# A change to a kernel

A Trainium2 kernel in Tile. Each change is traced through the code before it is run; then its result is given, and at the end why.

## The inputs

From the reference program:

~~~python
D_MODEL = 1024
BATCH = 1
SEQ = 1024
DEPTH = 2
DEC_BATCH = 8
DEC_SEQ = 4
PAST_LEN = 2048
PAGE_SIZE = 128
N_EVEN = (DEPTH + 1) // 2
N_ODD = DEPTH // 2
A_HEADS = 4
A_QK_DIM = 64
A_V_DIM = 2 * A_QK_DIM
A_Q_W = A_HEADS * 2 * A_QK_DIM
A_V_W = A_HEADS * A_V_DIM
B_CH = 512
CONV_W = 31
EVEN_IN = 2 * A_Q_W + A_V_W + 2 * B_CH
EVEN_MIX = A_V_W + B_CH
C_WIDTH = D_MODEL
GROUP_CH = 16
N_GROUPS = C_WIDTH // GROUP_CH
STATE_P = 64
D_FF = 4 * D_MODEL
Q_BLOCK = 128
RMS_EPS = 1e-6
SUBLN_EPS = 1e-5
LN_EPS = 1e-5
DT_MIN = 1e-3
DT_MAX = 1e-1
kernel_name = "hybrid_diffattn_conformer_s5_step"
_first_inputs = setup_inputs
_narrow_inputs = setup_inputs
~~~

The reference program's inputs, by name, type and shape:

~~~text
x_prompt: float32 [1, 1024, 1024]
x_sample: float32 [8, 4, 1024]
cache_k: float32 [1, 160, 128, 4, 2, 64]
cache_v: float32 [1, 160, 128, 4, 128]
page_table: int32 [8, 16]
state_conv: float32 [1, 8, 30, 512]
state_ssm_re: float32 [1, 8, 64, 64]
state_ssm_im: float32 [1, 8, 64, 64]
g_mix_pre: float32 [2, 1024]
g_mix_post: float32 [2, 1024]
g_ffn_pre: float32 [2, 1024]
g_ffn_post: float32 [2, 1024]
w_in_even: float32 [1, 1024, 2560]
lambda_qk: float32 [1, 4, 64]
subln_g: float32 [1, 128]
conv_w: float32 [1, 31, 512]
conv_b: float32 [1, 512]
conv_ln_g: float32 [1, 512]
conv_ln_b: float32 [1, 512]
w_out_even: float32 [1, 1024, 1024]
w_in_odd: float32 [1, 1024, 1024]
ssm_a_re: float32 [1, 64, 64]
ssm_a_im: float32 [1, 64, 64]
ssm_b_re: float32 [1, 64, 64, 16]
ssm_b_im: float32 [1, 64, 64, 16]
ssm_c_re: float32 [1, 64, 16, 64]
ssm_c_im: float32 [1, 64, 16, 64]
ssm_d: float32 [1, 1024]
ssm_log_dt: float32 [1, 64]
w_gate_odd: float32 [1, 1024, 1024]
w_out_odd: float32 [1, 1024, 1024]
w_ffn_up: float32 [2, 1024, 4096]
w_ffn_down: float32 [2, 4096, 1024]
~~~

## The kernel

This version passes the check below. Parts that the changes do not touch are left out, as marked.

~~~python
import math
from contextlib import ExitStack
import concourse.bass as bass
import concourse.tile as tile
from concourse import mybir
from concourse._compat import with_exitstack
F32 = mybir.dt.float32
F32R = mybir.dt.float32r
BF16 = mybir.dt.bfloat16
I32 = mybir.dt.int32
AF = mybir.ActivationFunctionType
ALU = mybir.AluOpType
AX = mybir.AxisListType
P = 128
D = 1024
KT = D // P
NP = 1024
NS = 32
T = NP + NS
CH = 352
NCH = T // CH
# ... lines 22 to 30 left out
def chunk(c):
    return slice(c * CH, (c + 1) * CH)
def blocks(c):
    out = []
    t = c * CH
    while t < (c + 1) * CH:
        lim = min((c + 1) * CH, NP if t < NP else T)
        n = min(P, lim - t)
        out.append((t, n))
        t += n
    return out
class Step:
    def __init__(self, ctx, tc, a, o):
# ... lines 44 to 47 left out
        self.dram = ctx.enter_context(tc.tile_pool(name="dram", bufs=1, space=bass.MemoryType.DRAM))
# ... lines 49 to 53 left out
        st = ExitStack()
# ... lines 55 to 60 left out
    def S(self, name, dt=F32):
        return self.slabs.tile([P, T], dt, tag="slab", name=self.nm(name))
    def H(self, name, dt=F32):
        return self.half.tile([P, CH], dt, tag="h", bufs=NH, name=self.nm(name))
    def PS(self, name, dt=F32):
        return self.ps.tile([P, 512], dt, tag="ps", name=self.nm(name))
    def C(self, shape, name, dt=F32):
        return self.cst.tile(shape, dt, tag=name, name=name)
    def V(self, n):
        if self.vn + n > T:
            self.vs, self.vn = self.S("keep"), 0
        v = self.vs[:, self.vn:self.vn + n]
        self.vn += n
        return v
    def dma(self, out, in_):
        i = self.nc.sync.dma_start(out, in_)
        self.tc.keep_in_program_order(i)
        self.last_dma = i.ins
        return i
    def bg_add(self, gen, rate):
        self.bg.append([gen, rate, 0.0])
# ... lines 82 to 95 left out
        self.ident = self.C([P, P], "ident")
        nc.gpsimd.memset(self.ident, 0.0)
        nc.gpsimd.affine_select(self.ident, self.ident, pattern=[[-1, P]], compare_op=ALU.not_equal,
                                fill=1.0, base=0, channel_multiplier=1)
        onef = self.S("onef")[:, :P]
        nc.gpsimd.memset(onef, 1.0)
        self.ones = self.C([P, P], "ones", F32R)
# ... lines 103 to 106 left out
        for _ in self.gains(["g_mix_pre"]):
            pass
    def gains(self, names):
        nc = self.nc
        rows = self.S("grow")[:, :P]
# ... lines 112 to 116 left out
        pt = self.PS("gt")
# ... lines 118 to 134 left out
        nc.scalar.activation(out, ssq, AF.Abs_reciprocal_sqrt, scale=1.0 / D, bias=self.eps)
        nc.scalar.activation(t, out, AF.Square, scale=math.sqrt(0.5 / D))
# ... lines 137 to 139 left out
        pt = self.PS("cs")
# ... lines 141 to 144 left out
    def wprep(self, src, k, m, eng=None):
        nc = self.nc
        n = k * m
        raw, lo = self.S("wraw"), self.S("wlo", F32R)
# ... lines 149 to 159 left out
    def block(self, w, ms, X, c, pt=None, ks=None):
        first = pt is None
# ... lines 162 to 165 left out
        ks = ks or range(nk)
# ... lines 167 to 171 left out
    def split(self, hi, lo, x, scale=None):
# ... lines 173 to 188 left out
    def x_factor(self, xs, c, r):
# ... lines 190 to 199 left out
        pt = self.PS("rb")
        for i, (xt, t, n) in enumerate(xs):
            dg = self.H("t")[:, :P]
# ... lines 203 to 207 left out
    def x_rows(self, xs, c, x, r):
        nc = self.nc
        X, res, gk, l = x
        for k0 in range(0, KT, 3):
            n3 = min(3, KT - k0)
            raw = self.S("xr")
# ... lines 214 to 282 left out
    def end(self, y, c, s, gk, l, h):
        nc, o = self.nc, self.o
        rows = [(i * P, min(P, CH - i * P)) for i in range((CH + P - 1) // P)]
# ... lines 286 to 306 left out
        pt = self.PS("cs")
# ... lines 308 to 331 left out
    def posts(self, y, product, us, gk, l, res, nxt, early=None):
        hs = [self.res_load(res, c) for c in range(NCH if nxt is None else 1)]
        h = hs.pop(0)
        gen, self.fins = iter(()), []
        for c in range(NCH):
# ... lines 337 to 353 left out
            gen = self.post(y, c, s, gk, l, h, nxt)
# ... lines 355 to 360 left out
        for _ in range(n):
# ... lines 362 to 436 left out
    def ffn_seq(self, G):
        seq, f = [], 0
# ... lines 439 to 458 left out
    def ffn(self, l, X, r, res, nxt, G, early=None):
        nc = self.nc
        seq = self.ffn_seq(G)
# ... lines 462 to 467 left out
        last = len(seq) - 4
# ... lines 469 to 489 left out
        for i, e in enumerate(seq[:last]):
# ... lines 491 to 496 left out
            else:
                f, g, j = e[1:]
                hs = [hid[f + i_] for i_ in range(g)]
# ... lines 500 to 518 left out
        hs = [hid[28 + i_] for i_ in range(4)]
# ... lines 520 to 527 left out
    def ffn_q(self, l, X, r, res, nxt, early=None, beside=None):
        nc = self.nc
        w, self.pre = self.pre, {}
        hd = self.dram.tile([32, P, T], F32, name=self.nm("hid"))
# ... lines 532 to 534 left out
        def raw(u):
# ... lines 536 to 540 left out
        def up(u, c):
            pt = self.block(w[u], slice(0, P), X, c)
            t1 = self.H("t")
            nc.vector.scalar_tensor_tensor(t1, pt, 0.0, r[:, chunk(c)], op0=ALU.max, op1=ALU.mult)
            if slot[1] == 3:
                slot[:] = self.S("hp"), 0
            h = slot[0][:, chunk(slot[1])]
            slot[1] += 1
            nc.scalar.activation(h, t1, AF.Square)
            self.dma(hd[u][:, chunk(c)], h)
# ... lines 551 to 555 left out
        for c in range(NCH):
            self.chunk_ready(c)
            if c == NCH - 1:
                raw(NB)
                steps = self.quads(raws[NB])
            for u in range(NB):
                up(u, c)
                if c == NCH - 1:
                    del w[u]
                    if u:
                        ops.append(next(steps))
# ... lines 567 to 569 left out
        for k in range(4):
            z = self.T[2][k][:, B:]
            self.split(X[k][0][:, B:], X[k][1][:, B:], z)
            self.T[2][k] = z = None
        both = lambda t: [(z[:, :B], z[:, B:]) for z in t]
        lo, hi = slice(0, B), slice(B, T)
        rhs = [[(h[:, lo], l_[:, lo]) for h, l_ in X[:4]], both(self.T[1]), [(h[:, lo], l_[:, lo]) for h, l_ in X[4:]],
               [(h[:, hi], l_[:, hi]) for h, l_ in X[:4]], both(self.T[0]), [(h[:, hi], l_[:, hi]) for h, l_ in X[4:]],
               both(self.T[3])]
        self.T = None
        hid, wd = {}, {}
        seq = [("d", 4 * f, 4, j) for f in range(8) for j in range(4)]
        def prep(i):
            if i < len(seq) and i not in wd:
                wd[i] = self.ffn_prep(l, seq[i])
        def hload(u):
            if u < 32 and u not in hid:
                z = self.S("hr")
                self.dma(z, hd[u])
# ... lines 589 to 598 left out
        first, more = True, None
        for u in range(NB, 32, 2):
# ... lines 601 to 604 left out
            else:
                raw(u + 2)
            nsteps = None
            for p in range(7):
                while len(ops) <= p:
                    ops.append(next(steps))
                wh, wl = ops[p]
                for x in range(2):
                    xs = slice(264 * x, 264 * x + 264)
                    pt = self.PS("mq")[:, :264]
# ... lines 615 to 617 left out
                    c0, c1 = slice(264 * x, 264 * x + 264), slice(B + 264 * x, B + 264 * x + 264)
# ... lines 619 to 635 left out
                if p == 5:
                    nc.vector.scalar_tensor_tensor(hu, hu, 0.0, r, op0=ALU.max, op1=ALU.mult)
                    nc.scalar.activation(hu, hu, AF.Square)
                    self.dma(hd[u], hu)
                if more is not None:
                    next(more, None)
                elif p >= 0:
                    if nsteps is None:
                        nsteps = self.quads(raws[u + 2])
                        raws.pop(u, None)
                    nxt_ops.append(next(nsteps))
            nc.vector.scalar_tensor_tensor(hv, hv, 0.0, r, op0=ALU.max, op1=ALU.mult)
            nc.scalar.activation(hv, hv, AF.Square)
            self.dma(hd[u + 1], hv)
# ... lines 650 to 658 left out
        last = len(seq) - 4
        for i, (_, f, g, j) in enumerate(seq[:last]):
            prep(i + 2)
            hload(f + 4 + j)
            hs = [hid[f + i_] for i_ in range(4)]
            for m in range(2):
# ... lines 665 to 667 left out
                for c in range(NCH):
                    pt = self.block(wd[i], slice(m * P, (m + 1) * P), hs, c)
                    yc = y[k][:, chunk(c)]
# ... lines 671 to 675 left out
            del wd[i]
            if j == 3:
                for i_ in range(4):
                    del hid[f + i_]
        for j in range(4):
            prep(last + j)
        self.drain()
        hs = [hid[28 + i_] for i_ in range(4)]
        if nxt is not None:
            nxt[0].extend((self.S("zh", F32R), self.S("zl", F32R)) for _ in range(KT))
        def product(c, s):
            for k in range(KT):
                pt = self.block(wd[last + k // 2], slice((k % 2) * P, (k % 2 + 1) * P), hs, c)
                yc = y[k][:, chunk(c)]
# ... lines 690 to 701 left out
    def gemm_post(self, w, Z, gk, l, res, nxt, early=None):
# ... lines 703 to 705 left out
        for m in range(4):
            prep(m + 2)
            y.append(self.S("y"))
            for c in range(NCH):
                pt = self.block(wt[m], slice(0, P), Z, c)
                nc.scalar.copy(y[m][:, chunk(c)], pt)
            del wt[m]
        prep(6)
        prep(7)
        for m in range(4, 8):
            y.append(self.S("y"))
        def product(c, s):
            for m in range(4):
                self.ysum(y[m], c, m, s)
            for m in range(4, 8):
                pt = self.block(wt[m], slice(0, P), Z, c)
                nc.scalar.copy(y[m][:, chunk(c)], pt)
# ... lines 723 to 736 stand in the diff
        lq = self.S("lq")[:, :256]
        nc.scalar.dma_start(lq, a["lambda_qk"][0:1].rearrange("o f d -> o (f d)").broadcast_to([P, 256]))
        st = self.S("cst")
        nc.scalar.dma_start(st[0:1, :P], a["subln_g"][0:1, :])
        nc.scalar.dma_start(st[1:5, :P], a["conv_b"][0].rearrange("(k p) -> k p", p=P))
# ... lines 742 to 745 left out
        self.pt_sb = self.C([1, P], "ptab", I32)
        nc.scalar.dma_start(self.pt_sb, a["page_table"].rearrange("(o b) n -> o (b n)", o=1))
        yield
        io = self.S("io")[:, :P].bitcast(I32)
        iop = self.C([P, 4], "iota_p", I32)
# ... lines 751 to 754 left out
        pb = self.C([P, 8], "pbits", I32)
# ... lines 756 to 761 left out
        nc.vector.scalar_tensor_tensor(pf[:, 5:6], pf[:, 2:3], 4.0, pf[:, 0:1], op0=ALU.mult, op1=ALU.add)
        self.nmask = []
        for g in range(2):
            m = self.V(NS)
            m2 = self.V(NS)
            nc.vector.tensor_scalar(m2, iof[:, :NS], -16.0 * g, None, op0=ALU.add)
# ... lines 768 to 770 left out
            nc.vector.tensor_scalar(m, m, -1.0, 1e30, op0=ALU.add, op1=ALU.mult)
            self.nmask.append(m)
# ... lines 773 to 776 left out
        self.cmask = self.V(64).bitcast(BF16)
        nc.vector.tensor_copy(self.cmask, cm)
        self.identb = self.V(64).bitcast(BF16)
        nc.vector.tensor_copy(self.identb, self.ident)
        lp = self.C([P, 8], "lam")
# ... lines 782 to 786 left out
        pt = self.PS("cp")
        nc.tensor.transpose(pt[:, :13], st[:13, :P], self.ident[:13, :13])
        for k in range(4):
            nc.tensor.transpose(pt[:, 16 + 32 * k:16 + 32 * k + 31], cw[:31, k * P:(k + 1) * P], self.ident[:31, :31])
        self.cv = self.C([P, 16], "cv")
        nc.vector.tensor_copy(self.cv[:, :13], pt[:, :13])
        self.taps = self.V(P).rearrange("p (k t) -> p k t", k=4)
# ... lines 794 to 800 stand in the diff
        nc.vector.tensor_scalar(self.gain_h, self.subg, -1.0, None, op0=ALU.mult)
    def lam(self):
        nc, lp = self.nc, self.lp
        nc.scalar.activation(lp[:, 2:4], lp[:, 0:2], AF.Exp)
        nc.vector.tensor_sub(lp[:, 4:5], lp[:, 3:4], lp[:, 2:3])
        self.co = self.C([P, 1], "co")
        nc.vector.tensor_scalar(self.co, lp[:, 4:5], -LAM, None, op0=ALU.add)
        self.rowco = self.C([P, 1], "rowco")
        nc.vector.tensor_scalar(lp[:, 5:6], self.co, -1.0, None, op0=ALU.add)
        nc.vector.tensor_scalar(self.rowco, lp[:, 5:6], self.pf[:, 1:2], 1.0, op0=ALU.mult, op1=ALU.add)
    def conv_state(self):
        nc, a = self.nc, self.a
        self.un = self.V(P).rearrange("p (k t) -> p k t", k=4)
        self.us = [self.V(272).rearrange("p (b t) -> p b t", b=8) for k in range(4)]
# ... lines 815 to 818 left out
        for h in range(2):
            st = st2[:, 512 * h:512 * h + 512]
            pt = self.PS("csT")
            for k in range(4):
                nc.tensor.transpose(pt[:, k * P:k * P + 120], st[:120, k * P:(k + 1) * P], self.ident[:120, :120])
# ... lines 824 to 827 left out
    def conv(self, k, u, acc):
        us, w = self.us[k], self.taps
        bias = self.cv[:, 1 + k:2 + k]
# ... lines 831 to 835 left out
        nc.vector.reduce_sum(acc[:, NP:T].rearrange("p (b t) -> p b t", b=8), pv, axis=AX.X)
        nc.vector.tensor_scalar(acc[:, NP:T], acc[:, NP:T], bias, None, op0=ALU.add)
        yield 1.2
        for i in range(31):
            if i == 0:
                nc.vector.tensor_scalar(acc[:, :NP], u[:, 0:NP], w[:, k, 0:1], bias, op0=ALU.mult, op1=ALU.add)
            else:
                nc.vector.scalar_tensor_tensor(acc[:, :NP], u[:, i:i + NP], w[:, k, i:i + 1], acc[:, :NP],
                                               op0=ALU.mult, op1=ALU.add)
            yield 1.15
    def convs(self, tiles, cd):
        nc = self.nc
        s = None
        for k in range(4):
            while k >= len(tiles):
                yield 1.0
            u, a = tiles[k], self.S("acc")
            tiles[k] = None
            yield from self.conv(k, u, a)
            u = None
            if k == 0:
                s = self.S("cn")
# ... lines 858 to 868 stand in the diff
        pt = self.PS("cvo")
        for k in range(4):
            nc.tensor.transpose(pt[:30, k * P:(k + 1) * P], u[k][:, 1024:1054], self.ident)
        st = self.S("cvo")
        nc.scalar.copy(st[:30, :512], pt[:30, :])
        self.dma(o["new_conv_prompt"][0, 0], st[:30, :512])
        yield 1.0
        pt = self.PS("cvo")
        for k in range(4):
            nc.tensor.transpose(pt[:NS, k * P:(k + 1) * P], self.un[:, k, :], self.ident)
        st = self.S("cvo")
        nc.scalar.copy(st[:NS, :512], pt[:NS, :])
        for b in range(8):
            self.dma(o["new_conv_sample"][0, b, 26:30, :], st[4 * b:4 * b + 4, :512])
    def rows_rsqrt(self, sq, n, m, r):
        nc = self.nc
        w = CH if n == T else min(n, 512)
        for n0 in range(0, n, w):
            c = slice(n0, n0 + w)
            pt = self.PS("cs")[:, :w]
            nc.tensor.matmul(pt, self.ones.bitcast(F32), sq[:, c], start=True, stop=True)
            nc.scalar.activation(r[:, c], pt, AF.Abs_reciprocal_sqrt, scale=1.0 / m, bias=self.eps5)
            nc.scalar.activation(sq[:, c], r[:, c], AF.Square, scale=math.sqrt(0.5 / m))
            yield 1.0
# ... lines 893 to 926 stand in the diff
        def prep(p):
            if p < 4 and p not in wt:
                wt[p] = self.wprep(w[:, 256 * p:256 * p + 256].rearrange("(k p) m -> p k m", p=P), 4, 256)
        return wt, prep
    def conv_half(self, cd, y):
        nc = self.nc
        while not self.normed:
# ... lines 934 to 936 left out
        for k in range(4):
            cz = self.S("cz")
            self.dma(cz, cd[k])
            Z.append((self.S("zh", F32R), self.S("zl", F32R)))
# ... lines 941 to 944 left out
        for m in range(8):
            if m % 2 == 0:
                prep(m // 2 + 2)
            y.append(self.S("y"))
            for c in range(NCH):
                pt = self.block(wt[m // 2], slice(m % 2 * P, m % 2 * P + P), Z, c)
                nc.scalar.copy(y[m][:, chunk(c)], pt)
# ... lines 952 to 959 left out
    def pages(self, x):
        src = self.a["cache_" + x][0].rearrange("n p h c d -> n p (h c d)" if x == "k" else "n p h d -> n p (h d)")
        raw = {}
        def load(i):
            if i < 64:
                g, pr, s = i // 32, i % 32 // 4, i % 4
                raw[i] = self.S("pg")
                for j, v in enumerate(self.page_numbers(16 * (4 * g + s) + 2 * pr, 2)):
                    self.dma(raw[i][:, 512 * j:512 * j + 512], src[bass.ds(v, 1)].rearrange("o p d -> p (o d)"))
        return load, raw
    def decode_k(self, qs, ks):
        nc = self.nc
        load, raw = self.pages("k")
        turned = {}
        def turn(i, j):
# ... lines 975 to 979 left out
            pt = self.PS("kT")
            for h in range(4):
                nc.tensor.transpose(pt[:, h * P:(h + 1) * P], raw[i][:, 512 * j + h * P:512 * j + (h + 1) * P], self.ident)
            pv = pt.rearrange("p (h t) -> p h t", h=4)
            if j == 0 or not self.projected:
                nc.scalar.copy(tv[:, :, j, :], pv)
            else:
                nc.vector.tensor_copy(tv[:, :, j, :], pv)
            if j:
                del raw[i]
        def strips(sc, g, cols, rhs):
# ... lines 991 to 996 stand in the diff
        for i in range(KA):
            for j in range(2):
                turn(i, j)
        for i in range(64):
            g, pr, s = i // 32, i % 32 // 4, i % 4
            load(i + LEADK)
# ... lines 1003 to 1005 left out
            if pr == 0 and s == 0:
                SA, SB = self.S("SA"), self.S("SB")
# ... lines 1008 to 1010 left out
            if q == 0:
                sc = self.PS("sc")
            kts = [turned.pop(i - 3 + e) for e in range(4)]
            strips(sc, g, slice(256 * q, 256 * q + 256), lambda s, h: kts[s][:, 256 * h:256 * h + 256])
            kts = None
            if q == 1:
                p2 = pr // 2
# ... lines 1018 to 1034 stand in the diff
        late = None
        for i in range(64):
            g, pr, s = i // 32, i % 32 // 4, i % 4
            load(i + LEADV)
            if pr == 0 and s == 0:
                while len(self.weights) <= g:
                    yield 1.0
                PT, tn = self.weights[g]
                O = self.PS("O")
                for e in range(4):
                    nc.tensor.matmul(O[32 * e:32 * e + 32, :], tn[:, 32 * e:32 * e + 32], vs, start=True, stop=False)
            if s < 3:
                continue
            pgs = [raw.pop(i - 3 + e) for e in range(4)]
# ... lines 1049 to 1065 left out
    def heads_of(self, ob, g, aS):
        nc = self.nc
        pt = self.PS("oh")
        for h in range(4):
            nc.tensor.transpose(pt[:, h * P:(h + 1) * P], ob[:, h * P:(h + 1) * P], self.ident)
# ... lines 1071 to 1075 left out
    def dec_softmax(self, g, SA, SB):
        nc = self.nc
        st = self.C([P, 8], f"dst{g}")
        nc.vector.reduce_max(st[:, 0:1], SA[:, :NP], axis=AX.X)
        nc.vector.reduce_max(st[:, 1:2], SB, axis=AX.X)
        nc.vector.tensor_max(st[:, 2:3], st[:, 0:1], st[:, 1:2])
        nc.vector.tensor_scalar(st[:, 2:3], st[:, 2:3], -0.125, None, op0=ALU.mult)
        nc.scalar.activation(SA[:, :NP], SA[:, :NP], AF.Exp, bias=st[:, 2:3], scale=0.125, accum_out=st[:, 3:4])
        nc.scalar.activation(SB, SB, AF.Exp, bias=st[:, 2:3], scale=0.125, accum_out=st[:, 4:5])
        nc.vector.tensor_add(st[:, 5:6], st[:, 3:4], st[:, 4:5])
        nc.vector.reciprocal(st[:, 6:7], st[:, 5:6])
        nc.vector.tensor_mul(st[:, 6:7], st[:, 6:7], self.rowco)
        nc.vector.tensor_scalar(SA[:, :NP], SA[:, :NP], st[:, 6:7], None, op0=ALU.mult)
        nc.vector.tensor_scalar(SB, SB, st[:, 6:7], None, op0=ALU.mult)
        self.ready = True
        yield SMW
        PT = []
        for q in range(4):
            pt = self.PS("pT")
            for j in range(4):
                kt = 4 * q + j
                S_ = SA if kt < 8 else SB
                nc.tensor.transpose(pt[:, j * P:(j + 1) * P], S_[:, (kt % 8) * P:(kt % 8 + 1) * P], self.ident)
            if q % 2 == 0:
                PT.append(self.S("PT")[:, :1024].rearrange("p (k r) -> p k r", k=8))
            tv = PT[-1][:, 4 * (q % 2):4 * (q % 2) + 4, :]
            nc.scalar.copy(tv, pt.rearrange("p (k r) -> p k r", k=4))
            yield 0.4
        pt = self.PS("pT")
        nc.tensor.transpose(pt[:NS, :P], SB[:, NP:T], self.ident)
        tn = self.tn[g]
# ... lines 1107 to 1123 stand in the diff
        for c in range(2):
            qp, kh, kl = (self.S(x, F32R) for x in ("qp", "kh_", "kl_"))
            own, other = slice(64 * c, 64 * c + 64), slice(64 - 64 * c, 128 - 64 * c)
            nc.scalar.copy(qp[own, n], q[own, n])
            nc.vector.tensor_sub(qp[other, n], q[own, n], qp[own, n])
# ... lines 1129 to 1135 stand in the diff
        nk = (i + 1) * P
        lq = slice(i * P, (i + 1) * P)
        parts = [], []
        both = [None]
        def product(c):
            kh, kl = K[c]
            for n0 in range(0, nk, 512):
                w = min(nk - n0, 512)
                wm = max(w, 256)
                sp = self.PS("sp")
                diag = n0 + w == nk
                nc.tensor.matmul(sp[:, :wm], Q[c][:, lq], kh[:, n0:n0 + wm], start=True, stop=False)
                nc.tensor.matmul(sp[:, :wm], Q[c][:, lq], kl[:, n0:n0 + wm], start=False, stop=not diag)
                if diag:
                    nc.tensor.matmul(sp[:, w - P:w], self.identb, self.cmask, start=False, stop=True)
                parts[c].append((sp, n0, w))
        def most(c):
            for x, (sp, n0, w) in enumerate(parts[c]):
# ... lines 1154 to 1160 left out
        def expo(c):
# ... lines 1162 to 1167 left out
            for x, (sp, n0, w) in enumerate(parts[c]):
                nc.scalar.activation(p[:, n0:n0 + w], sp[:, :w], AF.Exp, bias=st[:, 4 + c:5 + c], scale=0.125,
                                     accum_out=st[:, 6 + 2 * c + x:7 + 2 * c + x])
            pc.append(p)
# ... lines 1172 to 1187 left out
        nc.vector.tensor_copy(hs[:, i:i + 1], st[:, 10:11])
        nc.vector.scalar_tensor_tensor(st[:, 11:12], st[:, 6:7], st[:, 11:12], self.co, op0=ALU.mult, op1=ALU.mult)
        p0, p1 = pc
        nc.vector.scalar_tensor_tensor(p0[:, :nk], p1[:, :nk], st[:, 11:12], p0[:, :nk], op0=ALU.mult, op1=ALU.add)
    def turn(self, i, p0, W):
        nc = self.nc
        e = i % 2
        if e == 0:
            for x in range((i + 5) // 4):
                W.append(self.S("wT")[:, :1024].rearrange("p (k e t) -> p k e t", k=4, e=2))
        for x in range((i + 4) // 4):
            n = min(4, i + 1 - 4 * x)
            pt = self.PS("wT")
            for j in range(n):
                kt = 4 * x + j
                nc.tensor.transpose(pt[:, j * P:(j + 1) * P], p0[:, kt * P:(kt + 1) * P], self.ident)
# ... lines 1204 to 1209 left out
    def values(self, i, W, V, at, hs):
        nc = self.nc
        pt = self.PS("av")
        for e in range(2):
            n = i + e
            for kt in range(n):
                nc.tensor.matmul(pt[:, e * P:(e + 1) * P], W[kt // 4][:, kt % 4, e], V[:, kt], start=kt == 0, stop=kt == n - 1)
        nc.scalar.copy(at[:, (i - 1) * P:(i + 1) * P], pt[:, :256])
        for e in range(2):
            b = i - 1 + e
            nc.scalar.activation(self.H("t")[:, :P], pt[:, e * P:(e + 1) * P], AF.Square, scale=hs[:, b:b + 1],
                                 accum_out=hs[:, 8 + b:9 + b])
    def head_norm(self, at, hs):
        nc = self.nc
        r, x, y, t = (hs[:, 8 * j:8 * j + 8] for j in range(4))
        yield 1.0
        nc.vector.tensor_scalar(x, x, 1.0 / P, 1e-5, op0=ALU.mult, op1=ALU.add)
        nc.vector.tensor_copy(t, x.bitcast(I32))
        nc.vector.tensor_scalar(t, t, -0.5, 1597463007.0, op0=ALU.mult, op1=ALU.add)
        nc.vector.tensor_copy(y.bitcast(I32), t)
        yield 1.0
        for _ in range(3):
            nc.gpsimd.tensor_mul(t, y, y)
            nc.gpsimd.tensor_mul(t, t, x)
            nc.gpsimd.tensor_scalar(t, t, -0.5, 1.5, op0=ALU.mult, op1=ALU.add)
            nc.gpsimd.tensor_mul(y, y, t)
        nc.gpsimd.tensor_mul(y, y, r)
        yield 3.0
        for b in range(8):
            c = slice(b * P, (b + 1) * P)
# ... lines 1240 to 1246 stand in the diff
            if t == when:
                then()
# ... lines 1249 to 1261 stand in the diff
                h, i = blk[t - 1]
                if i % 2 == 0:
                    Ws[h, i // 2] = []
                yield from self.turn(i, pcs.pop(t - 1)[0], Ws[h, i // 2])
# ... lines 1266 to 1275 stand in the diff
        sq, r = self.S("sq"), self.S("sr")
        nc.scalar.activation(sq[:, :n], at[:, :n], AF.Square)
        yield 2.0
        yield from self.rows_rsqrt(sq, n, P, r)
        nc.vector.scalar_tensor_tensor(at[:, :n], at[:, :n], self.subg, r[:, :n], op0=ALU.mult, op1=ALU.mult)
        yield 1.0
    def tokens(self, src, n_tok, put):
        nc = self.nc
        for i in range(9):
            n = P if i < 8 else NS
            pt = self.PS("tok")
            for h in range(4):
                nc.tensor.transpose(pt[:n, h * P:(h + 1) * P], src[h][:, i * P:i * P + n], self.ident)
            st = self.S("tok")
            nc.scalar.copy(st[:n, :512], pt[:n, :])
            put(i, n, st)
            yield 0.5
# ... lines 1293 to 1299 stand in the diff
                wt[i] = self.wprep(self.unit_cols(win, seq[i]), KT, P)
        xs = {0: self.x_load(0)}
        X = [tuple(self.S(n, F32R) for n in ("xh", "xl")) for _ in range(KT)]
        res = self.dram.tile([KT, P, T], F32, name="res")
        x = X, res, "g_mix_pre", 0
        self.late = []
        r0 = self.V(CH)
        factor = self.x_factor(xs[0], 0, r0)
        next(factor)
        prep(0)
        xs[1] = self.x_load(1)
        for k, _ in enumerate(self.x_rows(xs[0], 0, x, None)):
            if k == K1:
                prep(1)
        qd = self.dram.tile([4, P, T], F32, name="qd")
        kd = self.dram.tile([4, P, T], F32, name="kd")
        vd = self.dram.tile([NP, 512], F32, name="vd")
# ... lines 1317 to 1323 stand in the diff
                out[i] = self.S("proj")
                if 12 <= m < 16:
                    nc.vector.memset(out[i][:, :30], 0.0)
            d = out[i]
            if pt is None:
                pt = self.block(wt[i], slice(0, P), X, c)
            o = 30 if 12 <= m < 16 else 0
            t0, t1 = c * CH, (c + 1) * CH
            if m >= 12 and (i >= NX or c == NCH - 1):
# ... lines 1333 to 1341 left out
                else:
# ... lines 1343 to 1345 left out
                    t1 = min(t1, NP)
                    nc.vector.tensor_mul(d[:, 30 + t0:30 + t1], pt[:, :t1 - t0], sg[:, t0:t1])
                if m < 16 and c == NCH - 1:
                    nc.vector.tensor_mul(self.us[m - 12][:, :, 30:34],
                                         pt[:, NP - t0:].rearrange("p (b t) -> p b t", b=8),
                                         sg[:, NP:T].rearrange("p (b t) -> p b t", b=8))
                    nc.gpsimd.tensor_copy(self.un[:, m - 12, :].rearrange("p (b t) -> p b t", b=8),
                                          self.us[m - 12][:, :, 30:34])
                    del out[i - 1]
# ... lines 1355 to 1359 left out
        def whole(i):
            del wt[i]
            m = seq[i]
            if m >= 16:
                return
            d = out.pop(i)
            if m >= 12:
                u.append(d)
                tiles.append(d)
                if m == 15:
                    self.bg_add(self.conv_out(list(u)), 1.0)
            elif m < 4:
                h = m
                self.dma(qd[h], d)
                for c in range(2):
                    rr = slice(64 * c, 64 * c + 64)
                    j = h * 8 + c * 4
                    nc.vector.tensor_copy(QB[rr, h, :, j:j + 4], d[rr, NP:T].rearrange("p (b t) -> p b t", t=4))
            else:
                kv.append(d)
# ... lines 1380 to 1387 stand in the diff
                    nc.vector.tensor_copy(kS[:, 32 * h:32 * h + 32], d[:, NP:T])
                if m == 7:
# ... lines 1390 to 1396 stand in the diff
                else o["new_k_sample"][0].rearrange("b t h c d -> (b t) (h c d)")
            self.dma(dst, st[:n, :512])
        def put_v(i_, n, st):
            if i_ < 8:
                self.dma(o["new_v_prompt"][0, 0, i_ * P:(i_ + 1) * P].rearrange("t h d -> t (h d)"), st[:, :512])
                self.dma(vd[i_ * P:(i_ + 1) * P], st[:, :512])
# ... lines 1403 to 1409 stand in the diff
            rows, pts = iter(()), []
            for i in range(NX):
                if c == 0:
                    prep(i + 1)
                    if i:
# ... lines 1415 to 1417 left out
                    elif i == 2:
                        for e in ahead:
                            next(e)
                pts.append(self.block(wt[i], slice(0, P), X, c))
                if c < NCH - 1 and i == FF[c]:
                    for _ in factors[c]:
                        pass
                if (c, i) in FS:
                    for _ in factor:
                        pass
                    rs.append(self.H("t"))
                    factors.append(self.x_factor(xs[len(rs)], len(rs), rs[-1]))
                    next(factors[-1])
                if i == 0:
                    continue
                for i0, pt in enumerate(pts[:-1] if i == 1 else ()):
                    part(i0, c, pt)
                    if c == NCH - 1:
                        whole(i0)
                part(i, c, pts[-1])
                if i == FX[c] and c < NCH - 1:
                    rows = self.x_rows(xs[c + 1], c + 1, x, rs[c])
                if i >= FX[c]:
                    for _ in range(4):
                        next(rows, None)
                if (c, i) == (1, 1):
                    for e in ahead:
                        for _ in e:
                            pass
                    self.bg_add(self.convs(tiles, cd), CV)
# ... lines 1448 to 1451 left out
                if c == NCH - 1:
                    whole(i)
            for _ in rows:
                pass
        QB = self.S("QB")[:, :1024]
        nc.gpsimd.memset(QB, 0.0)
        QB = QB.rearrange("p (h b r) -> p h b r", h=4, b=8)
        sv = self.S("vS")
        vS, kS = sv[:, :512], sv[:, 512:640]
        self.tn = [sv[:, 640 + P * i:768 + P * i] for i in range(2)]
# ... lines 1462 to 1467 stand in the diff
                part(i, c)
# ... lines 1469 to 1476 stand in the diff
                e[1] = RK
        self.bg_add(self.decode_v(vS, aS), RV)
        u = None
        y = []
        for us_ in self.prompt(first, qd, kd, vd, at, TH, lambda: self.bg_add(self.conv_half(cd, y), RC)):
            self.pump(us_)
        for e in self.bg:
            if e[0].__name__ == "conv_half":
                e[1] = RE
# ... lines 1486 to 1489 left out
        for us_ in self.finish(at, Z):
# ... lines 1491 to 1496 left out
        for _ in self.subln(av, P):
            pass
        for k in range(4):
            self.split(Z[k][0][:, NP:T], Z[k][1][:, NP:T], av[:, NS * k:NS * k + NS])
        X = Z + [(self.S("zh", F32R), self.S("zl", F32R)) for _ in range(4)]
        nxt = self.new(X, "g_ffn_pre", 0)
        def product(c, s):
            for m in range(8):
                pt = self.block(wt[m // 2], slice(m % 2 * P, m % 2 * P + P), Z, c)
                yc = y[m][:, chunk(c)]
# ... lines 1507 to 1511 left out
    def finish(self, at, Z):
        nc = self.nc
        for k in range(4):
            while any(e[0].__name__ == "head_norm" for e in self.bg):
                yield 1.0
            Z[k] = (self.S("zh", F32R), self.S("zl", F32R))
            for q in range(2):
                pt = self.PS("aT")
                for j in range(4):
                    c = slice((4 * q + j) * P, (4 * q + j + 1) * P)
                    nc.tensor.transpose(pt[:, j * P:(j + 1) * P], at[k][:, c], self.ident)
                zh, zl = (z[:, 512 * q:512 * q + 512] for z in Z[k])
                nc.scalar.activation(zh, pt, AF.Copy, scale=self.gain_h)
# ... lines 1525 to 1536 left out
class Step5(Step0):
    def q5(self):
        return self.V(32)
# ... lines 1540 to 1546 left out
    def round_(self, out, x, scale):
        self.ts(out, x, scale, ALU.mult, MAGIC, ALU.add)
        self.ts(out, out, -MAGIC, ALU.add)
    def horner(self, out, r, cs):
        self.ts(out, r, cs[-1], ALU.mult)
        for c in reversed(cs[:-1]):
            self.stt(out, out, c, r, ALU.add, ALU.mult)
    def exp_(self, out, x):
# ... lines 1555 to 1559 left out
        self.stt(r, n, -hi, t, ALU.mult, ALU.add)
        self.stt(r, n, -(LN2 - hi), r, ALU.mult, ALU.add)
        self.horner(out, r, [1.0 / math.factorial(i) for i in range(1, 8)])
        self.ts(out, out, 1.0, ALU.add)
        self.ts(n, n, 127.0, ALU.add, 8388608.0, ALU.mult)
        e = self.q5().bitcast(I32)
        nc.vector.tensor_copy(e, n)
        nc.vector.tensor_mul(out, out, e.bitcast(F32))
    def sincos(self, sn, cs, x):
# ... lines 1569 to 1573 left out
        for bits in (11, 11, 11, 24):
            c = head_bits(rest, bits)
            rest -= c
            self.stt(r, n, -c, src, ALU.mult, ALU.add)
# ... lines 1578 to 1581 left out
        self.stt(s, s, 1.0, r, ALU.add, ALU.mult)
        self.horner(c, r2, [-0.5, 1.0 / 24, -1.0 / 720, 1.0 / 40320, -1.0 / 3628800])
        self.ts(c, c, 1.0, ALU.add)
        ni = self.q5().bitcast(I32)
        bi = self.q5().bitcast(I32)
# ... lines 1587 to 1592 left out
        self.ts(b1, b1, -2.0, ALU.mult, 1.0, ALU.add)
# ... lines 1594 to 1609 left out
    def params5(self):
        nc, a, dr = self.nc, self.a, self.dram
        V = self.V
        self.vn = T
# ... lines 1614 to 1616 left out
        hs = self.S("hs")
        self.h0 = hs[:, 0:512].rearrange("p (i x b) -> p i x b", i=2, b=8)
        yield 30.0
        self.xs = hs[:, 512:1024].rearrange("p (i x b) -> p i x b", i=2, b=8)
        self.d5 = hs[:, 1024:1056]
# ... lines 1622 to 1624 left out
        for i, k in enumerate(("state_ssm_re", "state_ssm_im")):
# ... lines 1626 to 1630 left out
            pt = self.PS("hT")
            for j in range(4):
                nc.tensor.transpose(pt[:, j * P:(j + 1) * P], n[:, j * P:(j + 1) * P], self.ident)
            yield 1.0
            pv = pt.rearrange("p (b x e) -> p x b e", b=8, e=2)
            for e in range(2):
                h = slice(64 * e, 64 * e + 64)
# ... lines 1638 to 1644 left out
        for i, k in enumerate(("ssm_a_re", "ssm_a_im")):
# ... lines 1646 to 1652 left out
        pt = self.PS("pq")
        nc.tensor.transpose(pt[:, :32], dn[:32, :P], self.ident[:32, :32])
        for i, j in enumerate((0, 128, 384)):
            nc.tensor.transpose(pt[:, 128 + 64 * i:192 + 64 * i], nat[:64, j:j + 128], self.ident[:64, :64])
# ... lines 1657 to 1725 left out
        for k in range(4):
            n = 1 << k
            rb = [w.unsqueeze(2).broadcast_to([P, 32, n]) for w in rot[k]]
# ... lines 1729 to 1731 left out
        for m in range(16):
# ... lines 1733 to 1737 left out
            for k in range(4, 8):
                n = 1 << k
                rb = [w[:, xs].unsqueeze(2).broadcast_to([P, 2, n]) for w in rot[k]]
# ... lines 1741 to 1757 left out
        cq, nq = self.S("cq"), self.S("nq")
# ... lines 1759 to 1855 left out
        st, tmt, pks, W1 = {}, {}, {}, {}
# ... lines 1857 to 2005 left out
    def mixer1(self, X, r, res):
# ... lines 2007 to 2045 left out
        G = []
# ... lines 2047 to 2111 left out
~~~

## The check

Each version is built for the chip and then run in the instruction-level simulator with its race detector on. The run must end, and the outputs must be finite and agree with the reference within bounds. A version can fail by a data race, a semaphore race, a deadlock, NaN or inf, wrong values, a read of memory that it has not written, or a refusal by the build. The simulator fills memory that was never written with NaN and refuses most reads of bytes that still belong to an earlier tile. Tile gives a tile its slot at its first write; tiles of one tag take their slots in the order in which the code first writes them, while other ready work may be reordered; a deadlock over slots is found when the kernel is built. The race detector takes semaphore waits and drains, with what follows from them, as order. Queue order serves between TensorE's matmuls and transposes, except in the row-tile case below; on another engine it does not order a compute instruction's write after an earlier compute instruction's read, whatever the distance. It also counts as data races, when nothing orders them, two engines on one PSUM bank and 32-partition quadrant, reads included; two matmuls from different row tiles of one tiling mode into one bank and quadrant; and two Pool instructions in which different Q7 cores both read or both write the same 16 partitions, the cores being counted from each operand's start partition. A wait on an engine's compute instruction covers its earlier compute instructions. Most reads of SBUF or PSUM bytes last written under another tensor's name are refused, padding included.

## Change 1, to the kernel above

~~~diff
--- before.py
+++ after.py
@@ -723,14 +723,14 @@
                 self.ysum(y[m], c, m, s)
                 yield 3.7
         self.posts(y, product, 14.8, gk, l, res, nxt, early)
-LEADK, LEADV, RKI, RK, RV, SMW = 3, 6, 0.45, 1.4, 1.1, 6.0
+LEADK, LEADV, RKI, RK, RV, SMW = 3, 6, 0.85, 1.4, 1.1, 6.0
 NX, FX, LF = 4, (2, 2, 4), 2
 K1 = 2
 FS, FF = ((0, 1), (0, 2)), (2, 1)
 LAM = 0.8 - 0.6 * math.exp(-0.3 * 0)
-TH, RC, RE = 24, 1.0, 1.0
+TH, RC, RE = 14, 1.0, 1.0
 KA, SL = 1, 1.0
-CV, CN, DL = 0.7, 1.0, 5.0
+CV, CN, DL = 0.85, 1.0, 5.0
 class Step0(Step):
     def consts0(self):
         nc, a = self.nc, self.a
@@ -794,7 +794,6 @@
         nc.vector.tensor_copy(self.taps[:, :, :31], pt[:, 16:144].rearrange("p (k t) -> p k t", k=4)[:, :, :31])
         self.subg = self.C([P, 1], "subg")
         nc.vector.tensor_scalar(self.subg, self.cv[:, 0:1], LAM - 1.0, None, op0=ALU.mult)
-        nc.vector.tensor_scalar(self.cv[:, 5:9], self.cv[:, 5:9], -1.0, None, op0=ALU.mult)
         self.eps5 = self.C([P, 1], "eps5")
         nc.vector.memset(self.eps5, 1e-5)
         self.gain_h = self.C([P, 1], "gain_h")
@@ -858,11 +857,14 @@
                 nc.scalar.copy(s, a)
             else:
                 nc.gpsimd.tensor_add(s, s, a)
-            self.dma(cd[k], a)
-            a = None
+            if k < 3:
+                self.dma(cd[k], a)
+                a = None
         while not self.projected:
             yield 1.0
-        self.bg_add(self.conv_norm(s, cd), CN)
+        gen = self.conv_norm(s, a, cd)
+        next(gen)
+        self.bg_add(gen, CN)
     def conv_out(self, u):
         nc, o = self.nc, self.o
         yield 12.0
@@ -893,34 +895,70 @@
             nc.vector.scalar_tensor_tensor(sq[:, c], pt, 1e-5 * m, sq[:, c], op0=ALU.add, op1=ALU.mult)
             nc.vector.scalar_tensor_tensor(r[:, c], sq[:, c], -1.5, r[:, c], op0=ALU.add, op1=ALU.mult)
             yield 1.0
-    def conv_norm(self, s, cd):
-        nc = self.nc
-        acc = [self.S("acc") for _ in range(4)]
-        for k in range(4):
+    def conv_norm(self, s, last, cd):
+        nc = self.nc
+        acc = [self.S("acc") for _ in range(3)]
+        for k in range(3):
             self.dma(acc[k], cd[k])
+        acc.append(last)
+        last = None
         yield DL
-        q, r = self.S("cq"), self.S("cr")
         for c in range(NCH):
             pt = self.PS("cs")
             nc.tensor.matmul(pt[:, :CH], self.ones.bitcast(F32), s[:, chunk(c)], start=True, stop=True)
-            nc.scalar.activation(r[:, chunk(c)], pt[:, :CH], AF.Copy, scale=1.0 / 512)
-            yield 0.6
+            for k in range(4):
+                a = acc[k][:, chunk(c)]
+                nc.vector.scalar_tensor_tensor(a, pt[:, :CH], -1.0 / 512, a, op0=ALU.mult, op1=ALU.add)
+                yield 0.6
+        s = None
+        rows = [b for c in range(NCH) for b in blocks(c)]
+        pt = self.PS("vs")
+        sq = []
         for k in range(4):
-            nc.vector.tensor_sub(acc[k], acc[k], r)
-            nc.scalar.activation(s if k == 0 else q, acc[k], AF.Square)
-            if k:
-                nc.vector.tensor_add(s, s, q)
-            yield 2.5
-        yield 4.0
-        yield from self.rows_rsqrt(s, T, 512, r)
-        for k in range(4):
-            nc.vector.tensor_mul(acc[k], acc[k], r)
-            yield 2.0
+            sq.append(self.S("cq"))
+            nc.scalar.activation(sq[k], acc[k], AF.Square)
+            yield 1.1
+        for i, (t, n) in enumerate(rows):
+            for k in range(4):
+                nc.tensor.matmul(pt[:n, i:i + 1], sq[k][:, t:t + n], self.ones.bitcast(F32)[:, 0:1], start=k == 0, stop=k == 3)
+        sq = None
+        yield 2.0
+        m = self.V(48)
+        x, y, t_ = (m[:, 16 * j:16 * j + 10] for j in range(3))
+        nc.vector.memset(m, 1.0)
+        x3, p3 = (z[:, 0:9].rearrange("p (c i) -> p c i", i=3) for z in (m, pt))
+        for n, v, q in ((P, x3[:, :, 0:2], p3[:, :, 0:2]), (96, x3[:, 0:2, 2:3], p3[:, 0:2, 2:3]), (64, m[:, 8:9], pt[:, 8:9]),
+                        (NS, m[:, 9:10], pt[:, 9:10])):
+            nc.vector.tensor_scalar(v[:n], q[:n], 1.0 / 512, 1e-5, op0=ALU.mult, op1=ALU.add)
+        self.root(x, y, t_)
+        yield 3.0
+        for c in range(NCH):
+            rb = self.PS("rb")
+            for t, n in blocks(c):
+                i = rows.index((t, n))
+                dg = self.H("t")[:, :P]
+                nc.vector.tensor_scalar(dg[:n, :n], self.ident[:n, :n], y[:n, i:i + 1], None, op0=ALU.mult)
+                nc.tensor.matmul(rb[:, t - c * CH:t - c * CH + n], self.ones.bitcast(F32)[:n, :], dg[:n, :n], start=True, stop=True)
+            yield 1.0
+            for k in range(4):
+                a = acc[k][:, chunk(c)]
+                nc.vector.tensor_mul(a, a, rb[:, :CH])
+                yield 0.6
         for k in range(4):
             nc.scalar.activation(acc[k], acc[k], AF.Silu, scale=self.cv[:, 5 + k:6 + k], bias=self.cv[:, 9 + k:10 + k])
         for k in range(4):
             self.dma(cd[k], acc[k])
         self.normed = True
+    def root(self, x, y, t):
+        nc = self.nc
+        nc.vector.tensor_copy(t, x.bitcast(I32))
+        nc.vector.tensor_scalar(t, t, -0.5, 1597463007.0, op0=ALU.mult, op1=ALU.add)
+        nc.vector.tensor_copy(y.bitcast(I32), t)
+        for _ in range(3):
+            nc.vector.tensor_mul(t, y, y)
+            nc.vector.tensor_mul(t, t, x)
+            nc.vector.tensor_scalar(t, t, -0.5, 1.5, op0=ALU.mult, op1=ALU.add)
+            nc.vector.tensor_mul(y, y, t)
     def out_units(self, half):
         wt = {}
         w = self.a["w_out_even"][0][512 * half:512 * half + 512]
@@ -991,6 +1029,14 @@
             for h in range(4):
                 for s in range(4):
                     nc.tensor.matmul(sc[32 * s:32 * s + 32, cols], qs[:, h, 4 * g + s, :], rhs(s, h), start=h == 0, stop=h == 3)
+        held = []
+        def fresh():
+            while held and self.kready:
+                g, SA, SB = held.pop(0)
+                sc = self.PS("sc")
+                strips(sc, g, slice(0, NS), lambda s, h: ks[:, 32 * h:32 * h + 32])
+                nc.vector.tensor_add(SB[:, NP:T], sc[:, :NS], self.nmask[g])
+                self.bg_add(self.dec_softmax(g, SA, SB), 1.0)
         for i in range(LEADK):
             load(i)
         yield 0.0
@@ -1018,17 +1064,15 @@
                 nc.scalar.copy((SA if p2 < 2 else SB)[:, 512 * (p2 % 2):512 * (p2 % 2) + 512], sc)
             yield 2.4
             if pr == 7:
-                while not self.kready:
-                    yield 1.0
-                sc = self.PS("sc")
-                strips(sc, g, slice(0, NS), lambda s, h: ks[:, 32 * h:32 * h + 32])
-                nc.vector.tensor_add(SB[:, NP:T], sc[:, :NS], self.nmask[g])
-                yield 0.5
-                self.bg_add(self.dec_softmax(g, SA, SB), 1.0)
+                held.append((g, SA, SB))
+            fresh()
+        while held:
+            yield 1.0
+            fresh()
     def decode_v(self, vs, aS):
         nc = self.nc
         load, raw = self.pages("v")
-        while not self.ready:
+        while not (self.ready and self.projected and self.vready):
             yield 1.0
         for i in range(LEADV):
             load(i)
@@ -1107,17 +1151,19 @@
         nc.scalar.copy(tn[:NS], pt[:NS, :P])
         self.weights.append((PT, tn))
         yield 0.1
-    def head_load(self, h, qd, kd, vd):
-        q, v = self.S("q"), self.S("v")
+    def head_load(self, h, qd, kd):
+        q = self.S("q")
         k = [self.S("k") for _ in range(2)]
         self.dma(q[:, :NP], qd[h, :, :NP])
         for c in range(2):
             for e in range(2):
                 self.dma(k[c][64 * e:64 * e + 64, :NP], kd[h, 64 * c:64 * c + 64, :NP])
-        vv = v[:, :1024].rearrange("p (i d) -> p i d", i=8)
-        self.dma(vv, vd[:NP, h * P:(h + 1) * P].rearrange("(i p) d -> p i d", p=P))
-        return q, k, v
-    def head_split(self, q, k, v):
+        return q, k
+    def values_load(self, h, vd):
+        v = self.S("v")[:, :1024].rearrange("p (i d) -> p i d", i=8)
+        self.dma(v, vd[:NP, h * P:(h + 1) * P].rearrange("(i p) d -> p i d", p=P))
+        return v
+    def head_split(self, q, k):
         nc = self.nc
         Q, K = [], []
         n = slice(0, NP)
@@ -1129,7 +1175,7 @@
             self.split(kh[:, n], kl[:, n], k[c][:, n])
             Q.append(qp)
             K.append((kh, kl))
-        return Q, K, v[:, :1024].rearrange("p (i d) -> p i d", i=8)
+        return Q, K
     def scores(self, i, qk, st, hs, pc):
         nc = self.nc
         Q, K = qk
@@ -1240,7 +1286,7 @@
             nc.gpsimd.tensor_scalar(at[:, c], at[:, c], y[:, b:b + 1], None, op0=ALU.mult)
         yield 3.0
     def prompt(self, first, qd, kd, vd, at, when, then):
-        raw, hd = {}, {0: first}
+        raw, hd, V = {}, {0: first}, {}
         blk = [(h, i) for h in range(4) for i in range(8)]
         pcs, Ws, hs = {}, {}, []
         for t in range(len(blk) + 2):
@@ -1249,13 +1295,17 @@
             if t < len(blk):
                 h, i = blk[t]
                 if i == 3 and h < 3:
-                    raw[h + 1] = self.head_load(h + 1, qd, kd, vd)
+                    raw[h + 1] = self.head_load(h + 1, qd, kd)
+                if i == 1:
+                    for _ in self.vgen:
+                        pass
+                    V[h] = self.values_load(h, vd)
                 if i == 0:
                     at.append(self.S("at"))
                     hs.append(self.V(32))
                 st = self.half.tile([P, 12], F32, tag="pst", bufs=3, name=self.nm("pst"))
                 pcs[t] = []
-                yield from self.scores(i, hd[h][:2], st, hs[h], pcs[t])
+                yield from self.scores(i, hd[h], st, hs[h], pcs[t])
                 if i == 7 and h < 3:
                     hd[h + 1] = self.head_split(*raw.pop(h + 1))
             if 1 <= t <= len(blk):
@@ -1266,10 +1316,10 @@
             if t >= 2:
                 h, i = blk[t - 2]
                 if i % 2:
-                    self.values(i, Ws.pop((h, i // 2)), hd[h][2], at[h], hs[h])
+                    self.values(i, Ws.pop((h, i // 2)), V[h], at[h], hs[h])
                     yield 0.33 * (i + 1)
                 if i == 7:
-                    del hd[h]
+                    del hd[h], V[h]
                     self.bg_add(self.head_norm(at[h], hs[h]), SL)
     def subln(self, at, n):
         nc = self.nc
@@ -1293,7 +1343,7 @@
     def mixer0(self):
         nc, a, o = self.nc, self.a, self.o
         win = a["w_in_even"][0]
-        seq = [16, 12, 17, 13, 0, 1, 2, 3, 18, 14, 19, 15, 8, 9, 10, 11, 4, 5, 6, 7]
+        seq = [16, 12, 17, 13, 0, 1, 2, 3, 18, 14, 19, 15, 4, 5, 6, 7, 8, 9, 10, 11]
         wt, out = {}, {}
         def prep(i):
             if i < len(seq) and i not in wt:
@@ -1317,7 +1367,7 @@
         cd = self.dram.tile([4, P, T], F32, name="cd")
         aS = self.V(P).rearrange("p (h b t) -> p h b t", h=4, b=8)
         tiles, kv, u = [], [], []
-        self.normed = self.projected = self.kready = False
+        self.normed = self.projected = self.kready = self.vready = False
         def part(i, c, pt=None):
             m = seq[i]
             if c == 0:
@@ -1380,8 +1430,8 @@
                 if m < 8:
                     h = m - 4
                     self.dma(kd[h], d)
-                    if h == 1:
-                        first.append(self.head_load(0, qd, kd, vd))
+                    if h == 0:
+                        first.append(self.head_load(0, qd, kd))
                     if h == 2:
                         first[0] = self.head_split(*first[0])
                     self.kready = h == 3
@@ -1390,7 +1440,8 @@
                     self.bg_add(self.tokens(list(kv), T, put_k), 1.0)
                     kv.clear()
                 elif m == 11:
-                    self.bg_add(self.tokens(list(kv), T, put_v), 0.2)
+                    self.vgen = self.tokens(list(kv), T, put_v)
+                    self.bg_add(self.vgen, 1.0)
                     kv.clear()
         def put_k(i_, n, st):
             dst = o["new_k_prompt"][0, 0, i_ * P:(i_ + 1) * P].rearrange("t h c d -> t (h c d)") if i_ < 8 \
@@ -1403,7 +1454,9 @@
             else:
                 self.dma(o["new_v_sample"][0].rearrange("b t h d -> (b t) (h d)"), st[:n, :512])
                 nc.scalar.copy(vS[:NS, :], st[:NS, :512])
+                self.vready = True
         first = []
+        self.weights, self.ready = [], False
         ahead = [self.gains(["g_mix_post", "g_ffn_pre", "g_ffn_post"]), self.consts0(), self.conv_state()]
         factors, rs = [], []
         for c in range(NCH):
@@ -1462,6 +1515,8 @@
         nc.gpsimd.memset(sv, 0.0)
         for i in range(NX, 20):
             prep(i + 2)
+            if i == 12:
+                self.lam()
             if i == NX + 4:
                 self.bg_add(self.decode_k(QB, kS), RKI)
             for c in range(NCH):
@@ -1469,8 +1524,6 @@
             whole(i)
         first = first[0]
         at = []
-        self.lam()
-        self.weights, self.ready = [], False
         self.projected = True
         for e in self.bg:
             if e[0].__name__ == "decode_k":
~~~

### Trace

1. Hunks in order.
 - Constants: `RKI` 0.45 to 0.85, `TH` 24 to 14, `CV` 0.7 to 0.85. These change only the rates and start points of background generators.
 - `consts0`: the negation of `self.cv[:, 5:9]` goes.
 - `convs`: the fourth `acc` slab stays on chip, and `conv_norm` is primed with `next(gen)`.
 - `conv_norm`: the mean is subtracted from PSUM, variances go into one bank `vs` column by column, then `root`, then a row broadcast through `rb` banks.
 - `decode_k`: `held` and `fresh` defer the new-token scores. `decode_v` waits on more flags.
 - `head_load` is split, `values_load` is new, and `prompt` has a dictionary `V`.
 - `mixer0`: K units now precede V units, `self.lam()` runs at i == 12, and `vgen` and `vready` are new.

2. Sign of the gain. In `rows_rsqrt` the last step is `(sq - 1.5) * r` with sq about 0.5, so r comes out negative, and the old negated gain undid that. In `root` the last factor is `-0.5*t + 1.5`, about 1, so y is positive. Silu with `scale=self.cv[:, 5 + k:6 + k]` then needs the gain without negation. `subln` still uses `rows_rsqrt` with `self.subg`, scaled by LAM - 1, which is negative. The signs agree.

3. Does `cd[3]` get read before it is written? `if k < 3` skips its store, and the loads run `for k in range(3)`. `acc.append(last)` supplies the fourth. The final `self.dma(cd[k], acc[k])` writes all four before `self.normed = True`, and `conv_half` reads `cd[k]` only after `while not self.normed`. Closed.

4. Mean: for c = 0, 1, 2 one matmul writes `pt[:, :352]`, and four `scalar_tensor_tensor` read all 352 columns: one PSUM input, one SBUF input, legal for VectorE. The result is a - sum/512. `s` is dropped only after the third chunk.

5. Variance indices by hand. `blocks(0)` gives 128, 128, 96; `blocks(1)` the same; `blocks(2)` starts at 704 and gives 128, 128, 64 (up to 1024), then 32. That is ten rows, 0 to 9. The reads: `p3[:, :, 0:2]` covers 0, 1, 3, 4, 6, 7 at 128 partitions; `p3[:, 0:2, 2:3]` covers 2 and 5 at 96; column 8 at 64; column 9 at 32. Every element read was written by a matmul with `pt[:n, i:i+1]`, and nothing unwritten is touched.

6. Do ten groups in one bank lose sums? The Trainium skill's PSUM page says a `first_mm` matmul clears the bank's bits but not its data, so two groups open at once would break. Here the k loop is inside the i loop: each column finishes at k == 3 before the next start. Data of finished columns stays. The groups are not interleaved, and the tile has a bank of its own.

7. `root`: `nc.vector.memset(m, 1.0)` fills 48 columns, so partitions above n hold 1.0 in x, finite. x is 0:10, y 16:26, t 32:42, disjoint. The operations are those of `head_norm`, moved from Pool to VectorE. `y.bitcast(I32)` is written before y is read. No NaN arises: x is at least 1e-5.

8. Does `V(48)` force a new permanent slab? Over printed lines: r0 352, aS 128, masks 128, 64 + 64, taps 128, un 128 give 992. In the order of the calls the first `us` of 272 joins r0, aS and un in the first slab (880), and the other three take a second (816), which the masks and one 64 bring to 1008. The other 64, the taps, four `hs` of 32 and 48 more reach 368 of 1056 in the third. It fits on the printed calls.

9. Broadcast: `rb[:, t - c * CH:...]` gets ones[:n, :].T @ diag(y) = y along columns; the blocks tile all 352 columns, so `rb[:, :CH]` is fully written. In chunk 2, K is 128, 128, 64, 32, all starting at partition 0. The race rule concerns different row tiles of one tiling mode in one bank and quadrant; K = 64 and K = 32 each occur once, both at row 0, so no such pair exists. VectorE reads after the matmuls through the tile's own dependency.

10. PSUM tiles: the new generator has `vs` and `rb` where the old had the one in `rows_rsqrt`, and `vs` is read out before `rb` is first written.

11. Unit order: indices 12 to 15 are now K, 16 to 19 V. `sv` is allocated and zeroed before the loop, so `kS[:, 32h...]` has its target. `kd[0]` and `qd[0]` are stored before `head_load(0)` at h == 0, and `head_split` takes two operands in both calls. `kv.clear()` at m == 7 empties the list before V. `kready` is set at h == 3 and no V unit clears it.

12. `lam` at i == 12 reads `lp` and `pf`, built by `consts0`, which was exhausted at (c, i) == (1, 1). `rowco` is first needed in `dec_softmax`, which `fresh` adds only when `kready`, at i == 15. `self.weights, self.ready` are now set before the chunk loop, and the later reset, which could have wiped an early result, is gone.

13. `fresh`: group 0 enters `held` before group 1, and `pop(0)` keeps that order, so `self.weights[g]` is appended in order with equal rates. `SB[:, NP:T]` is written there before `dec_softmax` reads all of SB. The trailing `while held` waits for `kready`.

14. V path: `vgen` is exhausted at t = 1 (`i == 1`) before `values_load(0)`, so all eight `vd` stores precede the load, tracked as a DRAM tile. The first use is at t = 3. At t = 9, `V[1]` is loaded, then `V[0]` and `hd[0]` are deleted. `vready` is set in `put_v(8)` after `vS[:NS, :]` is copied, and `decode_v` waits on it before its matmuls with `vs`. An exhausted generator in the background list yields only StopIteration; how the pump takes that is in omitted lines.

15. Slab pressure. `conv_norm` now peaks at 4 acc + 4 sq = 8, against 7. One more `acc` is held until `projected`, group 1's SA and SB can overlap a held group 0, and `TH` = 14 starts `conv_half` ten blocks earlier, with eight y slabs. Could slot order then form a cycle? The slab count, pump and y handling are in omitted lines, so the sum cannot be formed.

16. Weighing: each value, index, flag and write-before-read checked closes. The riskiest new access is the ten-column `vs` bank, closed by `start=k == 0, stop=k == 3` inside the row loop. What remains is a possible slot deadlock, which the printed lines do not show. The forecast is a pass.

Verdict before the run: it passes the check (chance of passing: 69 in 100).

### Result

The version passed the check. It also gave the right result on a Trainium2 chip.

## Why change 1 passed

A near version produced NaN or inf:

~~~text
NonfiniteError: vd_195 has 114688 nan elements, 87.5%
~~~

From that version to this one:

~~~diff
--- before.py
+++ after.py
@@ -912,5 +912,5 @@
                 yield 0.6
         s = None
-        rows = [(i * P, P if i < 8 else NS) for i in range(9)]
+        rows = [b for c in range(NCH) for b in blocks(c)]
         pt = self.PS("vs")
         sq = []
@@ -925,8 +925,10 @@
         yield 2.0
         m = self.V(48)
-        x, y, t_ = (m[:, 16 * j:16 * j + 9] for j in range(3))
+        x, y, t_ = (m[:, 16 * j:16 * j + 10] for j in range(3))
         nc.vector.memset(m, 1.0)
-        nc.vector.tensor_scalar(x[:, :8], pt[:, :8], 1.0 / 512, 1e-5, op0=ALU.mult, op1=ALU.add)
-        nc.vector.tensor_scalar(x[:NS, 8:9], pt[:NS, 8:9], 1.0 / 512, 1e-5, op0=ALU.mult, op1=ALU.add)
+        x3, p3 = (z[:, 0:9].rearrange("p (c i) -> p c i", i=3) for z in (m, pt))
+        for n, v, q in ((P, x3[:, :, 0:2], p3[:, :, 0:2]), (96, x3[:, 0:2, 2:3], p3[:, 0:2, 2:3]), (64, m[:, 8:9], pt[:, 8:9]),
+                        (NS, m[:, 9:10], pt[:, 9:10])):
+            nc.vector.tensor_scalar(v[:n], q[:n], 1.0 / 512, 1e-5, op0=ALU.mult, op1=ALU.add)
         self.root(x, y, t_)
         yield 3.0
@@ -934,6 +936,7 @@
             rb = self.PS("rb")
             for t, n in blocks(c):
+                i = rows.index((t, n))
                 dg = self.H("t")[:, :P]
-                nc.vector.tensor_scalar(dg[:n, :n], self.ident[:n, :n], y[:n, t // P:t // P + 1], None, op0=ALU.mult)
+                nc.vector.tensor_scalar(dg[:n, :n], self.ident[:n, :n], y[:n, i:i + 1], None, op0=ALU.mult)
                 nc.tensor.matmul(rb[:, t - c * CH:t - c * CH + n], self.ones.bitcast(F32)[:n, :], dg[:n, :n], start=True, stop=True)
             yield 1.0
@@ -1295,4 +1298,6 @@
                     raw[h + 1] = self.head_load(h + 1, qd, kd)
                 if i == 1:
+                    for _ in self.vgen:
+                        pass
                     V[h] = self.values_load(h, vd)
                 if i == 0:
@@ -1436,5 +1441,6 @@
                     kv.clear()
                 elif m == 11:
-                    self.bg_add(self.tokens(list(kv), T, put_v), 1.0)
+                    self.vgen = self.tokens(list(kv), T, put_v)
+                    self.bg_add(self.vgen, 1.0)
                     kv.clear()
         def put_k(i_, n, st):
~~~

It could most easily have broken at `values_load(0)`. That call DMAs a 128-column strip of `vd`, which only `put_v` fills, from a paced background generator. `tokens` yields after each `put`, so nothing in the pacing guarantees eight stores by block i == 1 of head 0. The line that does is `for _ in self.vgen:`: it runs the generator to its end, so all eight `vd` stores stand earlier in the program and Tile orders the load after them.

The near version only had `self.bg_add(self.tokens(list(kv), T, put_v), 1.0)`. Its message fits: the strip is NP x 128 = 131072 elements, and 114688 NaN is 7/8. So one 128-row block had probably been stored and seven not. The number fits a load traced too early, since Tile cannot order a load after stores traced later.

The deciding rule, that Tile takes dependencies from the order in which instructions are traced, comes from the code and the description of Tile. That never-written memory is filled with NaN is the check's rule.

In the kernel before this change, V units came before K units and `head_load` for head 0 ran at h == 1. No printed line drains `tokens` there, so its protection lay in left-out lines, probably the pump's pacing.

The trace in hindsight. The forecast was right. Step 14 decided it: "`vgen` is exhausted at t = 1" before `values_load(0)`, so "all eight `vd` stores precede the load". It did not ask what the background rate alone would give, which is the failure the near version met.

Step 7 is false in "moved from Pool to VectorE": in `head_norm` the two copies and the magic-constant `tensor_scalar` were already `nc.vector`; of the operations that `root` repeats, only the four in the three-trip loop were Pool.

Steps 8, 13, 14 and 15 rest partly on left-out lines (other `V` calls, the pump, slab counts). The pass settles step 15's slot-deadlock doubt, and step 14's doubt about an exhausted generator in the background list.

To carry over. When a change moves a load of a DRAM tile whose stores come from a paced background generator, check that before the load is traced a line runs the generator to its end, or waits for a flag that it sets after its stores, as `while not self.normed` does; a rate alone does not ensure it.
